# A change to a kernel

A Trainium2 kernel in raw Bass. Each change is traced through the code before it is run; then its result is given, and at the end why.

## The inputs

From the reference program:

~~~python
D_MODEL = 1024
BATCH = 1
SEQ = 2048
DEPTH = 1
CHUNK = 64
Q_BLOCK = 128
MLA_HEADS = 8
MLA_NOPE = 64
MLA_ROPE = 32
MLA_V = 64
MLA_Q_RANK = 256
MLA_KV_RANK = 128
ROPE_THETA = 10000.0
D_MLA = MLA_HEADS * MLA_V
HG_HEADS = 4
HG_DK = 128
HG_DV = 128
D_HG = HG_HEADS * HG_DV
D_MIX = D_MLA + D_HG
IN_SIZES = (MLA_Q_RANK, MLA_KV_RANK, MLA_ROPE, HG_HEADS * HG_DK, HG_HEADS * HG_DV, HG_HEADS * HG_DK, HG_HEADS * HG_DV)
IN_COLS = sum(IN_SIZES)
N_GROUPS = 4
EXPERTS_PER_GROUP = 8
N_EXPERTS = N_GROUPS * EXPERTS_PER_GROUP
TOP_K = 2
D_EXPERT = 512
MOE_BLOCK = 128
RMS_EPS = 1e-6
LN_EPS = 1e-5
ALPHA = (2.0 * DEPTH) ** 0.25
BETA = (8.0 * DEPTH) ** -0.25
kernel_name = "hybrid_mla_hgrn2_hiermoe_deepnorm"
~~~

The reference program's inputs, by name, type and shape:

~~~text
x: float32 [1, 2048, 1024]
positions: int32 [1, 2048]
w_in: float32 [1, 1024, 2464]
q_norm_g: float32 [1, 256]
w_uq: float32 [1, 256, 768]
kv_norm_g: float32 [1, 128]
w_ukv: float32 [1, 128, 1024]
mla_out_g: float32 [1, 512]
hg_lb_logits: float32 [2, 512]
hg_norm_g: float32 [1, 128]
w_out: float32 [1, 1024, 1024]
ln1_g: float32 [1, 1024]
ln1_b: float32 [1, 1024]
w_router_group: float32 [1, 1024, 4]
b_router_group: float32 [1, 4]
w_router_expert: float32 [1, 1024, 32]
b_router_expert: float32 [1, 32]
w1: float32 [1, 32, 1024, 512]
w3: float32 [1, 32, 1024, 512]
w2: float32 [1, 32, 512, 1024]
ln2_g: float32 [1, 1024]
ln2_b: float32 [1, 1024]
~~~

## The kernel

This version passes the check below. Parts that the changes do not touch are left out, as marked.

~~~python
from contextlib import ExitStack
import numpy as np
import concourse.bass as bass
from concourse import mybir
F32 = mybir.dt.float32
I32 = mybir.dt.int32
U32 = mybir.dt.uint32
F32R = mybir.dt.float32r
ALU = mybir.AluOpType
ACT = mybir.ActivationFunctionType
AX = mybir.AxisListType.X
P = 128
SEQ, DM = 2048, 1024
KT = DM // P
# ... lines 15 to 21 left out
NT = SEQ // P
# ... lines 23 to 25 left out
NB = (SEQ * 2 + NE * (P - 1)) // P
FIELD = 64
LEAST = SEQ * 2 // P
NBP = NB + 3
SPAN = 256
NS = SEQ // SPAN
C = 32
NC = SPAN // C
TAIL_AT = SEQ - SPAN
# ... lines 35 to 53 left out
        self.op, self.cell, self.sem = op, cell, sem
# ... lines 55 to 64 left out
def shape_constants():
# ... lines 66 to 79 left out
    col[:, C_PAD] = SEQ + 1 + s
# ... lines 81 to 113 left out
def phase_a(nc, t, d):
    with ExitStack() as ctx:
        sb = lambda name, shape, dt=F32: ctx.enter_context(nc.sbuf_tensor(name, shape, dt))
        sems = []
        def sem(name):
            sems.append(nc.alloc_semaphore(name))
            return sems[-1]
        psum = lambda name: ctx.enter_context(nc.psum_tensor(name, [P, 512], F32))
# ... lines 122 to 163 left out
        r_ready = sem("r_ready"); r_turned = sem("r_turned"); r_out = sem("r_out"); c_steps = sem("c_steps"); stored = sem("r_stored")
# ... lines 165 to 180 left out
        with nc.Block() as block:
            @block.sync
            def _(sp):
                def store(m):
                    sp.wait_ge(r_out, m * 2 + 2)
                    sp.dma_start(rT[:, :, bass.ds(m * SPAN, SPAN)], ot[:]).then_inc(stored, 16)
# ... lines 187 to 215 left out
                sp.dma_start(pos_i, d["positions"].broadcast_to([P, SEQ])).then_inc(pos_loaded, 16)
# ... lines 217 to 227 left out
                sp.wait_ge(stored, 16 * NS)
# ... lines 229 to 385 left out
            def _(act):
# ... lines 387 to 417 left out
                def span(m, last):
# ... lines 419 to 462 left out
                    since(act, stored, m * 16)
# ... lines 464 to 700 left out
def phase_b(nc, t, d):
    with ExitStack() as ctx:
        sb = lambda name, shape, dt=F32: ctx.enter_context(nc.sbuf_tensor(name, shape, dt))
        sem = lambda name: ctx.enter_context(nc.semaphore(name))
        psum = lambda name, n=512: ctx.enter_context(nc.psum_tensor(name, [P, n], F32))
# ... lines 706 to 708 left out
        qT = sb("qT", [P, 2, SEQ])
        kT = sb("kT", [P, 4, SEQ])
        vs = sb("v_split", [P, 3, NT, 2 * VD], F32R)
        pr = [t["krp"]] + [sb(f"pr{i}", [P, SEQ]) for i in range(3)]
# ... lines 713 to 738 left out
        with nc.Block() as block:
# ... lines 740 to 930 left out
            def _(v):
                at = slice(TAIL_AT, SEQ)
# ... lines 933 to 1053 left out
        self.eng, self.sem, self.base, self.n = eng, sem, base, 0
# ... lines 1055 to 1058 left out
def phase_c(nc, t, d):
    with ExitStack() as ctx:
        sb = lambda name, shape, dt=F32: ctx.enter_context(nc.sbuf_tensor(name, shape, dt))
        sem = lambda name: ctx.enter_context(nc.semaphore(name))
        psum = lambda name, n=512: ctx.enter_context(nc.psum_tensor(name, [P, n], F32))
        wr, rb, ga = (t[n] for n in ("wr", "rb", "ga"))
        g1 = sb("g1", [P, DM]); b1 = sb("b1", [P, DM])
        c_loaded = sem("c_loaded")
        wh = sb("wo_hi", [P, KT, DM], F32R); wl = sb("wo_lo", [P, KT, DM], F32R)
        rts = sb("rts", [P, 4, 2 * P])
        rh = sb("rts_hi", [P, 2, 4, P], F32R); rl = sb("rts_lo", [P, 2, 4, P], F32R)
        xs = sb("xs", [P, 2, DM])
# ... lines 1071 to 1075 left out
        hp = sb("hp", [P, 2, DM])
# ... lines 1077 to 1088 left out
        normed = sem("normed"); h_steps = sem("h_steps"); h_ready = sem("h_ready"); stored = [sem("h_stored0"), sem("h_stored1")]
# ... lines 1090 to 1100 left out
        zd = d["z"][0:SEQ].rearrange("(s i p) n -> s i p n", p=P, i=2)
# ... lines 1102 to 1111 left out
        with nc.Block() as block:
            @block.sync
            def _(sp):
# ... lines 1115 to 1126 left out
                sp.dma_start(g1[:], d["ln1_g"].broadcast_to([P, DM])).then_inc(g_loaded, 16)
                sp.dma_start(b1[:], d["ln1_b"].broadcast_to([P, DM])).then_inc(g_loaded, 16)
                for name in ("rows", "before", "token"):
                    sp.dma_start(t[name][:], d[name]).then_inc(r_consts, 16)
                def step(m, last):
# ... lines 1132 to 1134 left out
                    for i in range(2):
# ... lines 1136 to 1141 left out
                        sp.dma_start(hd[m, i], hp[:, i]).then_inc(stored[i], 16)
                        sp.dma_start(zd[m, i], hp[:, i]).then_inc(stored[i], 16)
# ... lines 1144 to 1146 left out
                for i in range(2):
                    sp.wait_ge(stored[i], 32 * STEPS)
# ... lines 1149 to 1284 left out
            def _(v):
# ... lines 1286 to 1303 left out
                def step(m, first, last):
# ... lines 1305 to 1312 left out
                    for i in range(2):
                        v.wait_ge(mixed, m * 2 + 1 + i)
                        v.wait_ge(x_loaded, m * 16 + 16)
                        if not first:
                            v.wait_ge(stored[i], m * 32)
# ... lines 1318 to 1369 left out
def phase_d(nc, t, d):
    with ExitStack() as ctx:
        sb = lambda name, shape, dt=F32: ctx.enter_context(nc.sbuf_tensor(name, shape, dt))
        sem = lambda name: ctx.enter_context(nc.semaphore(name))
# ... lines 1374 to 1384 left out
        rk = ctx.enter_context(nc.psum_tensor("dW", [P, 2, LATE, NE], F32))
        tk = ctx.enter_context(nc.psum_tensor("dT", [P, 512], F32))
        sh = ctx.enter_context(nc.psum_tensor("dS", [P, 512], F32))
        xr = ctx.enter_context(nc.psum_tensor("dX", [P, 512], F32))
# ... lines 1389 to 1393 left out
        with nc.Block() as block:
# ... lines 1395 to 1440 left out
                step(v.tensor_scalar(t["last"][:], bend[:, NE - 1:NE], -1.0, None, ALU.add))
# ... lines 1442 to 1490 left out
            def _(sp):
# ... lines 1492 to 1495 left out
                sp.dma_start(d["z"][SEQ:SEQ + P], d["h"][0:P]).then_inc(copied, 16)
                sp.wait_ge(copied, 16)
def phase_e(nc, t, d):
    with ExitStack() as ctx:
        sb = lambda name, shape, dt=F32: ctx.enter_context(nc.sbuf_tensor(name, shape, dt))
        sem = lambda name: ctx.enter_context(nc.semaphore(name))
        psum = lambda name, n=512: ctx.enter_context(nc.psum_tensor(name, [P, n], F32))
        class Weights:
            def __init__(self, name, k, n):
                self.src = d[name][0].rearrange("e (k p) n -> e p k n", p=P)
                self.raw = t[name + "_raw"]
                self.hi = sb(name + "_hi", [P, k, n], F32R) if name != "w2" else t["at_row"][:].rearrange("p a (k b) r -> p (a k) (b r)", k=k // 2)
                self.k = k
                self.loaded = t[name + "_loaded"]
                self.hi_ready, self.lo_ready = sem(name + "_hi_ready"), sem(name + "_lo_ready")
                self.used = sem(name + "_used")
            def words(self, o):
                return self.raw[:, bass.ds((o & 1) * self.k, self.k)]
        w1, w3, w2 = Weights("w1", KT, DE), Weights("w3", KT, DE), Weights("w2", DE // P, DM)
        idx, xg, idx_ready, gathered = t["idx"], t["xg"], t["idx_ready"], t["gathered"]
        sidx = sb("sidx", [P, 1], U32); gcol = sb("gcol", [P, 1])
        spare = t["at_tok"][:].rearrange("p k n r -> p (k n r)")
        xh, xl = (spare[:, i * DM:(i + 1) * DM].rearrange("p (k n) -> p k n", k=KT) for i in range(2))
        uh, ul = (spare[:, 2 * DM + i * DE:2 * DM + (i + 1) * DE].rearrange("p (k n) -> p k n", k=DE // P) for i in range(2))
        up = sb("up", [P, DE])
        y = sb("y", [P, DM])
        X = [psum("eX0"), psum("eX1")]; U = psum("eU"); H1 = psum("eH1"); H3 = psum("eH3"); Y = [psum("eY0"), psum("eY1")]
        x_turned = sem("xg_turned"); xh_ready = sem("xh_ready"); xl_ready = sem("xl_ready")
        silu = sem("silu_done"); gated = sem("gated"); up_turned = sem("up_turned"); uh_ready = sem("uh_ready"); ul_ready = sem("ul_ready")
        y_dve = sem("y_dve"); y_act = sem("y_act"); stored = sem("y_added"); held = t["hold_e"]; gate_ready = sem("gate_ready"); home_ready = sem("home_ready")
        def by_side(eng, b, act):
            if isinstance(b, int):
                act(b & 1)
            else:
                for side in range(2):
                    with eng.If((b & 1) == side):
                        act(side)
        four = lambda a: a.rearrange("p (k n) -> p k n", k=4)
        def cell(eng, name, b):
            low, top = {"ords": (0, NE * (FIELD ** 3 + FIELD ** 2 + FIELD + 1)), "bexp": (0, NE - 1), "last": (LEAST - 1, NB - 1)}[name]
            col = t[name][0:1, b:b + 1] if isinstance(b, int) else t[name][0:1, bass.ds(b, 1)]
            return eng.value_load(col, min_val=low, max_val=top)
        class Order:
            def __init__(self, eng, b):
                word = cell(eng, "ords", b)
                field = lambda n: (word >> (6 * n)) & (FIELD - 1)
                self.after, self.here, self.before, self.before2 = (field(n) for n in (3, 2, 1, 0))
        def blocks(eng, stage):
            last = cell(eng, "last", 0)
            stage(0)
            stage(1)
            with eng.Fori(2, NB) as b:
                with eng.If(b <= last):
                    stage(b)
            return last
        def where_new(eng, o, before, act):
            with eng.If(o > before):
                act(o, before)
        with nc.Block() as block:
            @block.sync
            def _(sp):
                def load(w, b, o, before):
                    e = cell(sp, "bexp", b)
                    def fetch(side):
                        if before is not None:
                            sp.wait_ge(w.hi_ready, before)
                        sp.dma_start(w.raw[:, side * w.k:(side + 1) * w.k].bitcast(F32),
                                     w.src[bass.ds(e, 1)].rearrange("o p k n -> p (o k) n")).then_inc(w.loaded, 16)
                    by_side(sp, o, fetch)
                def other(b, o, before, *ws):
                    where_new(sp, o, before, lambda o, before: [load(w, b, o, before) for w in ws])
                def stage(b):
                    if isinstance(b, int) and b == 0:
                        return
                    order = Order(sp, b)
                    other(b, order.here, order.before, w1, w3)
                    if not isinstance(b, int):
                        other(b - 1, order.before, order.before2, w2)
                for name, src in (("g2", "ln2_g"), ("b2", "ln2_b")):
                    sp.dma_start(t[name][:], d[src].broadcast_to([P, DM])).then_inc(t["ln2_loaded"], 16)
# ... lines 1576 to 1581 stand in the diff
                def gather(b, before):
                    if not isinstance(b, int) or b > 0:
                        pool.wait_ge(gathered, b * 16)
                    if not isinstance(b, int) or b > 1:
                        pool.wait_ge(x_turned, b * 2 - 2)
                    pool.wait_ge(idx_ready, b + 1)
                    hold(nc.gpsimd, before)
                    def fetch(side):
                        nc.gpsimd.indirect_dma_start(out=xg[:, side], out_offset=None, in_=d["h"],
                                                     in_offset=bass.IndirectOffsetOnAxis(ap=idx[:, side:side + 1], axis=0)).then_inc(gathered, 16)
                    by_side(pool, b, fetch)
                def scatter(b, before):
                    pool.wait_ge(home_ready, b + 1)
                    pool.wait_ge(y_dve, b + 1)
                    pool.wait_ge(y_act, b + 1)
                    hold(nc.gpsimd, before)
                    nc.gpsimd.indirect_dma_start(out=d["z"], out_offset=bass.IndirectOffsetOnAxis(ap=sidx[:, 0:1], axis=0),
                                                 in_=y[:], in_offset=None, compute_op=ALU.add).then_inc(stored, 16)
                def stage(b):
                    if not isinstance(b, int) or b > 1:
                        gather(b + 1, b * 2 - 1)
                        scatter(b - 2, b * 2)
                    else:
                        gather(b + 1, b + 1)
                last = blocks(pool, stage)
                scatter(last - 1, last * 2 + 1)
                scatter(last, last * 2 + 2)
                pool.wait_ge(gathered, last * 16 + 32)
                pool.wait_ge(stored, last * 16 + 16)
                hold(nc.gpsimd, last * 2 + 3)
            @block.tensor
            def _(pe):
                def turn_x(b):
                    pe.wait_ge(gathered, b * 16 + 16)
                    if not isinstance(b, int) or b > 0:
                        pe.wait_ge(xh_ready, b * 2)
                        pe.wait_ge(xl_ready, b * 2)
                    def turn(side):
                        for k in range(KT):
                            ins = pe.transpose(X[k // 4][:, (k % 4) * P:(k % 4 + 1) * P], xg[:, side, k * P:(k + 1) * P], t["ident"][:])
                            if k % 4 == 3:
                                ins.then_inc(x_turned, 1)
                    by_side(pe, b, turn)
                def first(b, o):
                    for w, H, free in ((w1, H1, silu), (w3, H3, gated)):
                        if not isinstance(b, int) or b > 0:
                            pe.wait_ge(free, b)
                        pe.wait_ge(w.hi_ready, o)
                        if w is w1:
                            pe.wait_ge(xh_ready, b * 2 + 2)
                            pe.wait_ge(xl_ready, b * 2 + 2)
                        for k in range(KT):
                            pe.matmul(H[:], xh[:, k, :], w.hi[:, k, :], start=(k == 0), stop=False)
                            pe.matmul(H[:], xl[:, k, :], w.hi[:, k, :], start=False, stop=False)
                        pe.wait_ge(w.lo_ready, o)
                        lo = w.words(o)
                        for k in range(KT):
                            ins = pe.matmul(H[:], xh[:, k, :], lo[:, k, :], start=False, stop=(k == KT - 1))
                        ins.then_inc(w.used, 1)
                def second(b, o):
                    if not isinstance(b, int) or b > 0:
                        pe.wait_ge(y_dve, b)
                        pe.wait_ge(y_act, b)
                    pe.wait_ge(uh_ready, b + 1)
                    pe.wait_ge(ul_ready, b + 1)
                    pe.wait_ge(w2.hi_ready, o)
                    K2 = DE // P
                    for half in range(2):
                        at = slice(half * 512, (half + 1) * 512)
                        for k in range(K2):
                            pe.matmul(Y[half][:], uh[:, k, :], w2.hi[:, k, at], start=(k == 0), stop=False)
                            pe.matmul(Y[half][:], ul[:, k, :], w2.hi[:, k, at], start=False, stop=False)
                    pe.wait_ge(w2.lo_ready, o)
                    lo = w2.words(o)
                    for half in range(2):
                        at = slice(half * 512, (half + 1) * 512)
                        for k in range(K2):
                            ins = pe.matmul(Y[half][:], uh[:, k, :], lo[:, k, at], start=False, stop=(k == K2 - 1))
                    ins.then_inc(w2.used, 1)
                def turn_up(b):
# ... lines 1662 to 1694 left out
            def _(act):
# ... lines 1696 to 1701 left out
                def y_part(b):
                    act.wait_ge(w2.used, b + 1)
                    act.wait_ge(gate_ready, b + 1)
                    if not isinstance(b, int) or b > 0:
                        act.wait_ge(stored, b * 16)
                    nc.scalar.activation(y[:, 512:], Y[1][:], ACT.Copy, scale=gcol[:, 0:1]).then_inc(y_act, 1)
                def stage(b):
                    later = not isinstance(b, int) or b > 0
                    order = Order(act, b)
                    act.wait_ge(w1.used, b + 1)
                    if later:
                        act.wait_ge(up_turned, b)
                    nc.scalar.activation(up[:], H1[:], ACT.Silu).then_inc(silu, 1)
                    if later:
                        split_hi(act, w2, b - 1, order.before, order.before2)
                    split_hi(act, w1, b + 1, order.after, order.here)
                    x_part(b + 1)
                    split_hi(act, w3, b + 1, order.after, order.here)
                    if later:
                        y_part(b - 1)
                    act.wait_ge(up_turned, b + 1)
                    if later:
                        act.wait_ge(w2.used, b)
                    nc.scalar.copy(uh, four(U[:])).then_inc(uh_ready, 1)
                split_hi(act, w1, 0)
                x_part(0)
                split_hi(act, w3, 0)
                last = blocks(act, stage)
                order = Order(act, last)
                split_hi(act, w2, last, order.here, order.before)
                y_part(last)
            @block.vector
            def _(v):
                def index(b):
                    if not isinstance(b, int) or b > 1:
                        v.wait_ge(gathered, b * 16 - 16)
                    v.tensor_scalar(idx[:, bass.ds(b & 1, 1)], t["tok"][:, bass.ds(b, 1)], 0.0, None, ALU.add).then_inc(idx_ready, 1)
                def x_part(b):
                    for n in range(2):
                        v.wait_ge(xh_ready, b * 2 + 1 + n)
                        v.tensor_tensor(xl[:, 4 * n:4 * n + 4, :], four(X[n][:]), xh[:, 4 * n:4 * n + 4, :].bitcast(F32),
                                        ALU.subtract).then_inc(xl_ready, 1)
                def y_part(b):
                    v.wait_ge(w2.used, b + 1)
                    if not isinstance(b, int) or b > 0:
                        v.wait_ge(stored, b * 16)
                    v.tensor_scalar(sidx[:], t["home"][:, bass.ds(b, 1)], 0.0, None, ALU.add).then_inc(home_ready, 1)
                    v.wait_ge(gate_ready, b + 1)
                    v.tensor_scalar(y[:, 0:512], Y[0][:], gcol[:, 0:1], None, ALU.mult).then_inc(y_dve, 1)
                def gate(b):
                    if not isinstance(b, int) or b > 0:
                        v.wait_ge(y_act, b)
                        v.wait_ge(y_dve, b)
                    v.tensor_scalar(gcol[:], t["share"][:, bass.ds(b, 1)], 1.0, None, ALU.mult).then_inc(gate_ready, 1)
                def stage(b):
                    later = not isinstance(b, int) or b > 0
                    order = Order(v, b)
                    index(b + 2)
                    if later:
                        gate(b - 1)
                        split_lo(v, w2, b - 1, order.before, order.before2)
                    v.wait_ge(silu, b + 1)
                    v.wait_ge(w3.used, b + 1)
                    v.tensor_tensor(up[:], up[:], H3[:], ALU.mult).then_inc(gated, 1)
                    x_part(b + 1)
                    split_lo(v, w1, b + 1, order.after, order.here)
                    if later:
                        y_part(b - 1)
                    v.wait_ge(uh_ready, b + 1)
                    v.tensor_tensor(ul, four(U[:]), uh.bitcast(F32), ALU.subtract).then_inc(ul_ready, 1)
                    split_lo(v, w3, b + 1, order.after, order.here)
                index(1)
                x_part(0)
                split_lo(v, w1, 0)
                split_lo(v, w3, 0)
                last = blocks(v, stage)
                order = Order(v, last)
                gate(last)
                split_lo(v, w2, last, order.here, order.before)
                y_part(last)
def phase_f(nc, t, d):
    with ExitStack() as ctx:
# ... lines 1784 to 1804 stand in the diff
                sp.wait_ge(stored, 16 * NT)
            @block.gpsimd
            def _(pool):
                pool.wait_ge(loaded, 32)
                for i in range(0, NT, 2):
                    pool.wait_ge(scaled, i + 1)
                    nc.gpsimd.tensor_tensor(z[:, i], z[:, i], b2[:], ALU.add).then_inc(done, 1)
            @block.scalar
            def _(act):
                def take_root(i):
                    act.wait_ge(aggr, i + 1)
                    nc.scalar.activation(sd[:, i:i + 1], mv[:, i, 1:2], ACT.Sqrt, bias=t["cols"][:, C_ZEPS:C_ZEPS + 1]).then_inc(root, 1)
                def norm(i):
                    act.wait_ge(factored, i * 2 + 2)
                    nc.scalar.activation(z[:, i], z[:, i], ACT.Identity, scale=rstd[:, i:i + 1], bias=nmr[:, i:i + 1]).then_inc(normed, 1)
                def add_up(i):
                    act.wait_ge(z_loaded[i], 16)
                    if i > 1:
                        act.wait_ge(sums, i - 1)
                    nc.scalar.activation(junk[:], z[:, i], ACT.Copy, accum_out=s1[:, i:i + 1]).then_inc(sums, 1)
                    act.wait_ge(sums, i)
                    nc.scalar.activation(junk[:], z[:, i], ACT.Square, accum_out=s2[:, i:i + 1]).then_inc(sums, 1)
                add_up(1)
                take_root(0)
                take_root(1)
                for i in range(0, NT, 2):
                    norm(i)
                    if i + 2 < NT:
                        add_up(i + 3)
                        take_root(i + 2)
                    norm(i + 1)
                    if i + 2 < NT:
                        take_root(i + 3)
            @block.vector
            def _(v):
                hold = Hold("memset", t["cell"], held_v)
                def moment(i):
                    mean, var = mv[:, i, 0:1], mv[:, i, 1:2]
                    v.wait_ge(sums, i + 1)
                    v.tensor_scalar(mean, s1[:, i:i + 1], 1.0 / DM, None, ALU.mult).then_inc(moments, 1)
                    v.wait_ge(moments, i)
                    v.tensor_scalar(s1[:, i:i + 1], mean, mean, None, ALU.mult).then_inc(moments, 1)
                    v.wait_ge(moments, i + 1)
                    v.tensor_scalar(var, s2[:, i:i + 1], 1.0 / DM, s1[:, i:i + 1], ALU.mult, ALU.subtract).then_inc(aggr, 1)
                def measure(i):
                    if odd(i):
                        return moment(i)
                    v.wait_ge(z_loaded[i], 16)
                    for half in range(2):
                        v.bn_stats(st[:, i, half], z[:, i, half * 512:(half + 1) * 512]).then_inc(stats, 1)
                    v.wait_ge(stats, i + 2)
                    hold(v, i // 2)
                    v.bn_aggr(mv[:, i], st[:, i]).then_inc(aggr, 1)
                def factors(i):
                    v.wait_ge(root, i + 1)
                    v.reciprocal(rstd[:, i:i + 1], sd[:, i:i + 1]).then_inc(factored, 1)
                    v.wait_ge(factored, i * 2 + 1)
                    v.tensor_scalar(nmr[:, i:i + 1], mv[:, i, 0:1], rstd[:, i:i + 1], -1.0, ALU.mult, ALU.mult).then_inc(factored, 1)
                def gain(i):
                    v.wait_ge(normed, i + 1)
                    v.tensor_tensor(z[:, i], z[:, i], g2[:], ALU.mult).then_inc(scaled, 1)
                    if odd(i):
                        v.wait_ge(scaled, i + 1)
                        v.tensor_tensor(z[:, i], z[:, i], b2[:], ALU.add).then_inc(done_dve, 1)
                v.wait_ge(loaded, 32)
                measure(0)
                moment(1)
                factors(0)
                factors(1)
                for i in range(0, NT, 2):
                    gain(i)
                    if i + 2 < NT:
                        measure(i + 2)
                        moment(i + 3)
                        factors(i + 2)
                    gain(i + 1)
                    if i + 2 < NT:
                        factors(i + 3)
def build(nc, d):
    with ExitStack() as ctx:
        t = {}
        def keep(ctx, name, shape, dt=F32):
            t[name] = ctx.enter_context(nc.sbuf_tensor(name, shape, dt))
        for name in ("ident", "fold", "causal", "ones"):
            keep(ctx, name, [P, P])
        keep(ctx, "stack", [P, VD])
        keep(ctx, "cols", [P, 8])
        keep(ctx, "cell", [P, 8])
        keep(ctx, "lg", [P, NT, NG + NE])
        t["w_in_loaded"] = [ctx.enter_context(nc.semaphore(f"w_in_loaded{i}")) for i in range(len(W_PARTS) + 2)]
        t["x_loaded"] = ctx.enter_context(nc.semaphore("x_loaded"))
        with ExitStack() as attn:
            part = [P, KT, D_HG]
            with ExitStack() as early:
                for name in ("wi_lo", "wi_hi", "wq_lo"):
                    keep(early, name, part, F32R)
            keep(attn, "cqn", [P, 2, SEQ])
            for name in ("ckvn", "krp", "trig", "turns"):
                keep(attn, name, [P, SEQ])
            t["late_raw"] = t["turns"][:, 0:3 * SPAN].rearrange("p (n s) -> p n s", n=3)
            t["late_root"] = t["turns"][:, 3 * SPAN:5 * SPAN].rearrange("p (n s) -> p n s", n=2)
            for name, n in (("gq", 2), ("gkv", 1)):
                keep(attn, name, [P, n])
            with ExitStack() as proj:
                with ExitStack() as early:
                    for name in ("wq_hi", "wg_lo", "wg_hi"):
                        keep(early, name, part, F32R)
                keep(proj, "pos_i", [P, 2, SEQ], I32)
                keep(proj, "xT1_hi", [P, KT, SPAN], F32R)
                keep(proj, "xT1_lo", [P, KT, SPAN], F32R)
                for name, n in (("cqr", 3), ("csq", 3), ("crs", 2)):
                    keep(proj, name, [P, 2, n, SPAN])
                for name in ("wf_lo", "wf_hi"):
                    keep(proj, name, part, F32R)
                t["w_lo"] = {w: t[f"w{w}_lo"] for w in "fiqg"}
                t["w_hi"] = {w: t[f"w{w}_hi"] for w in "fiqg"}
                t["restart"] = t["lg"][:].rearrange("p a b -> p (a b)")[:, SPAN:2 * SPAN]
                keep(proj, "xt", [P, 2, DM])
                for name, n in (("ghg", 1), ("lb", HG), ("oml", HG), ("noml", HG)):
                    keep(proj, name, [P, n])
                phase_a(nc, t, d)
            phase_b(nc, t, d)
        route_and_experts(nc, t, d)
def route_and_experts(nc, t, d):
    with ExitStack() as ctx:
        def keep(ctx, name, shape, dt=F32):
            t[name] = ctx.enter_context(nc.sbuf_tensor(name, shape, dt))
        for name, dt in (("share", F32), ("home", I32), ("tok", I32), ("bexp", I32), ("ords", I32)):
            keep(ctx, name, [P, NBP], dt)
        keep(ctx, "last", [P, 1], I32)
        keep(ctx, "idx", [P, 2], U32)
        for name in ("ln2_loaded", "idx_ready", "gathered", "hold_e", "w1_loaded", "w3_loaded", "w2_loaded"):
            t[name] = ctx.enter_context(nc.semaphore(name))
        for name, shape in (("rows", [3 * NE + P]), ("before", [P]), ("token", [NT]), ("carry", [NE]), ("gexp", [NT, NG]), ("de", [NT]),
                            ("oh", [2, NT, NE]), ("q", [2, NT]), ("wr", [KT, NG + NE]), ("rb", [NG + NE]), ("ga", [4])):
            keep(ctx, name, [P] + shape)
        for name in ("at_row", "at_tok"):
            keep(ctx, name, [P, 2, NT, P], F32R)
# ... lines 1943 to 1948 stand in the diff
            keep(experts, "xg", [P, 2, DM])
            phase_d(nc, t, d)
            phase_e(nc, t, d)
        phase_f(nc, t, d)
INPUTS = ("x", "positions", "w_in", "q_norm_g", "w_uq", "kv_norm_g", "w_ukv", "mla_out_g", "hg_lb_logits", "hg_norm_g",
          "w_out", "ln1_g", "ln1_b", "w_router", "b_router", "w1", "w3", "w2", "ln2_g", "ln2_b")
SCRATCH = (("xT", (NS, 2, P, KT, SPAN), F32), ("rT", (D_HG, SEQ), F32), ("a", (SEQ, HEADS * VD), F32), ("h", (SEQ, DM), F32), ("z", (SEQ + P, DM), F32))
def kernel(**inputs):
    import concourse.bacc as bacc
    from concourse.bass_utils import run_bass_kernel_spmd as run
    laid = lay_out(inputs)
    arrays = {n: laid[n] for n in INPUTS}
    arrays.update(shape_constants())
    arrays = {"in_" + n: np.ascontiguousarray(a) for n, a in arrays.items()}
    nc = bacc.Bacc("TRN2", target_bir_lowering=False, num_devices=1)
    d = {n[3:]: nc.dram_tensor(n, a.shape, mybir.dt.from_np(a.dtype), kind="ExternalInput").ap() for n, a in arrays.items()}
    for name, shape, dt in SCRATCH:
        d[name] = nc.dram_tensor("scratch_" + name, shape, dt, kind="Internal").ap()
    d["out"] = nc.dram_tensor("out", (1, SEQ, DM), F32, kind="ExternalOutput").ap()
    build(nc, d)
    r = run(nc, [arrays], core_ids=[0])
    return r.results[0]["out"]
~~~

## The check

Each version is built for the chip and then run in the instruction-level simulator with its race detector on. The run must end, and the outputs must be finite and agree with the reference within bounds. A version can fail by a data race, a semaphore race, a deadlock, NaN or inf, wrong values, a read of memory that it has not written, or a refusal by the build. The simulator fills memory that was never written with NaN and refuses most reads of bytes that still belong to an earlier tile.

## Change 1, to the kernel above

~~~diff
--- before.py
+++ after.py
@@ -1576,6 +1576,9 @@
                 last = blocks(sp, stage)
                 order = Order(sp, last)
                 other(last, order.here, order.before, w2)
+                sp.wait_ge(stored, last * 16 + 16)
+                for i in range(NT):
+                    sp.dma_start(t["fz"][:, i], d["z"][i * P:(i + 1) * P]).then_inc(t["z_loaded"][i], 16)
             @block.gpsimd
             def _(pool):
                 hold = Hold("add", t["cell"], held)
@@ -1784,21 +1787,19 @@
         sb = lambda name, shape, dt=F32: ctx.enter_context(nc.sbuf_tensor(name, shape, dt))
         sem = lambda name: ctx.enter_context(nc.semaphore(name))
         g2, b2, loaded = t["g2"], t["b2"], t["ln2_loaded"]
-        z = sb("fz", [P, NT, DM])
+        sb("fz_room", [P, NT, DM])
+        z = t["fz"]
         st = sb("fst", [P, NT, 2, 6]); mv = sb("fmv", [P, NT, 2]); sd = sb("fsd", [P, NT]); rstd = sb("frstd", [P, NT]); nmr = sb("fnmr", [P, NT])
         junk = sb("fjunk", [P, DM]); s1 = sb("fs1", [P, NT]); s2 = sb("fs2", [P, NT])
         odd = lambda i: i % 2 == 1
         sums = sem("f_sums"); moments = sem("f_moments"); done_dve = sem("f_done_dve")
-        z_loaded = [sem(f"f_z{i}") for i in range(NT)]
+        z_loaded = t["z_loaded"]
         stats = sem("f_stats"); aggr = sem("f_aggr"); root = sem("f_root"); factored = sem("f_factored")
         normed = sem("f_normed"); scaled = sem("f_scaled"); done = sem("f_done"); stored = sem("f_stored"); held_v = sem("hold_fv")
-        zd = d["z"][0:SEQ].rearrange("(i p) n -> i p n", p=P)
         od = d["out"][0].rearrange("(i p) n -> i p n", p=P)
         with nc.Block() as block:
             @block.sync
             def _(sp):
-                for i in range(NT):
-                    sp.dma_start(z[:, i], zd[i]).then_inc(z_loaded[i], 16)
                 for i in range(NT):
                     sp.wait_ge(done_dve if odd(i) else done, i // 2 + 1)
                     sp.dma_start(od[i], z[:, i]).then_inc(stored, 16)
@@ -1943,6 +1944,9 @@
         phase_c(nc, t, d)
         for name in ("g2", "b2"):
             keep(ctx, name, [P, DM])
+        t["z_loaded"] = [ctx.enter_context(nc.semaphore(f"f_z{i}")) for i in range(NT)]
+        with ExitStack() as norm:
+            keep(norm, "fz", [P, NT, DM])
         with ExitStack() as experts:
             for name, k, n in (("w1", KT, DE), ("w3", KT, DE), ("w2", DE // P, DM)):
                 keep(experts, name + "_raw", [P, 2 * k, n], F32R)
~~~

### Trace

1. Hunks in order. (a) Phase E, SP queue: after the last `w2` load, a wait on `stored` ("y_added"), then 16 DMAs from `d["z"]` into `t["fz"][:, i]`, each adding 16 to `z_loaded[i]`. (b) Phase F: `fz` becomes `fz_room`, `z` becomes `t["fz"]`, `z_loaded` comes from `t`, and `zd` goes. (c) Phase F's SP loses its 16 loads. (d) `route_and_experts`: 16 semaphores in `ctx`, and `fz` kept in a stack `norm` that closes before `experts` opens.

2. Where does `fz` lie? It takes 16 × 1024 × 4 = 65536 bytes per partition, after `b2`. `norm` closes with only that line inside, so its space is free again. `experts` then keeps `w1_raw` [P, 16, 512], 32768 bytes, and `w3_raw`, 32768 bytes, then `w2_raw` and `xg`. With space taken in stack order, `fz` covers exactly `w1_raw` and `w3_raw`, not `w2_raw`, `xg` or phase E's own buffers. The released-handle idiom already appears: `wi_lo` is kept in `early`, closed, and read later through `t["w_lo"]`.

3. Does phase F protect the range? `experts` is closed when phase F starts, so the top is again after `b2`; `fz_room`, the first `sb` there, has the same shape and takes the same 65536 bytes. `fst`, `fmv`, `fjunk`, `fs1` follow it. No phase F scratch lands in `z`.

4. May the SP reach the new wait for ever? `blocks(sp, stage)` returns `last`, and the final `w2` load is issued first. `scatter(last, ...)` raises `stored` after `y_dve` and `y_act`; those need loads already issued, none behind the new wait. With last = 40 the target is 656: scatters 0..40 give 41 × 16 = 656. The pool waits for the same sum. No cycle.

5. Does the count mean that every scatter landed? `y_part(b)` waits `stored` at `b * 16` on ACT and DVE before rewriting `y`, so scatter b follows completion of scatter b−1. Only one is in flight: b = 0 ends at 16, b = 1 at 32, b = last at the target. The Trainium skill's DMA page says that the full 16 means all data landed, so the DRAM reads of `z` are ordered after the last accumulate. Phase C's plain writes of `z` are closed by `sp.wait_ge(stored[i], 32 * STEPS)`.

6. Could a reader or writer still be in `w1_raw` or `w3_raw`? PE issues `first(last)` before `second(last)`, judging by the dependencies: `second` needs `uh_ready`, hence `up`, hence `silu` and `gated` from H1 and H3. Its lo reads end in `w.used`. ACT's `silu` waits `w1.used`, DVE's `gated` waits `w3.used`, and the last `y_part` waits `w2.used`. The chain to `y_dve`, `y_act`, the scatter and `stored` covers these reads. The in-place lo writes precede PE's `wait_ge(w.lo_ready, o)`; the raw reads for hi precede `hi_ready`.

7. Does a prefetch for block last+1 touch the raw words? SP loads `w1` and `w3` in stages up to `last`. ACT's and DVE's splits for b+1 go by `order.after` against `order.here`; at `last` a larger `after` would need a load that SP never issues. The code making `ords` and the split helpers are left out; the printed loads show no transfer beyond `last`. The remaining gather for last+1 writes `xg`, outside `fz`.

8. Do the moved loads keep their consumers' waits? Even tiles: `measure(i)` waits `z_loaded[i]` at 16. Odd tiles: `add_up(i)` waits the same. The later `norm`, `gain`, pool add and store follow through `aggr`, `root`, `factored`, `normed`, `scaled`. Each semaphore gets one DMA, 16, met only by that. The transfers may cross the phase boundary, as `ln2_loaded` does, and `z_loaded` lives in `ctx` beyond phase F.

9. Legality: source and destination are both [128, 1024] F32, DRAM to SBUF, on SP, no cast. For i = 15 rows 1920..2047 are read, inside SEQ. `zd` was used only by the removed loop. Phase E now holds 16 more semaphores; its 22 printed plus 7 shared plus these stay below the 256 on the core, of which some are reserved.

10. Forecast: the riskiest access is the DMA over `w1_raw` and `w3_raw` while phase E is ending; `sp.wait_ge(stored, last * 16 + 16)` closes it through the last scatter. What stays open is stack-like placement and the unseen order words. A pass is expected.

Verdict before the run: it passes the check (chance of passing: 86 in 100).

### Result

The version passed the check.

## Why change 1 passed

A near version read memory that it had not written, or went out of bounds:

~~~text
RuntimeError: Attempt to read data for sbuf tensor fz_kept (id: 178) accessed memory that's potentially conflicting with
  - fz (line 1931, 
~~~

From that version to this one:

~~~diff
--- before.py
+++ after.py
@@ -1788,5 +1788,6 @@
         sem = lambda name: ctx.enter_context(nc.semaphore(name))
         g2, b2, loaded = t["g2"], t["b2"], t["ln2_loaded"]
-        z = sb("fz_kept", [P, NT, DM])
+        sb("fz_room", [P, NT, DM])
+        z = t["fz"]
         st = sb("fst", [P, NT, 2, 6]); mv = sb("fmv", [P, NT, 2]); sd = sb("fsd", [P, NT]); rstd = sb("frstd", [P, NT]); nmr = sb("fnmr", [P, NT])
         junk = sb("fjunk", [P, DM]); s1 = sb("fs1", [P, NT]); s2 = sb("fs2", [P, NT])
~~~

The place where it could most easily have broken is the name under which phase F reads the bytes that phase E's SP queue loads. Those DMAs write `t["fz"][:, i]`, a tensor whose stack `norm` closes before `experts` opens.

In the near version phase F read through `z = sb("fz_kept", [P, NT, DM])`, a second tensor over the same space. The simulator refused the read: `fz_kept` "accessed memory that's potentially conflicting with" `fz`. The bytes had been written as `fz`, so under the new name they still belonged to another tensor. That rule comes from the message and the check's statement on bytes of an earlier tile.

Here `z = t["fz"]` makes reader and writer use one handle, and `sb("fz_room", [P, NT, DM])` is never accessed; it only holds the 65536 bytes per partition so that `fst`, `fmv` and `fjunk` are placed elsewhere.

Order is kept by `sp.wait_ge(stored, last * 16 + 16)`. The last scatter follows `y_dve` and `y_act`, which follow the last uses of `w1` and `w3`, whose raw buffers `fz` likely overlays. Each tile's reader waits for 16 on its own `z_loaded[i]`.

On a chip. No chip run of this version is shown, and a pass in the simulator leaves that open.

The trace in hindsight. The forecast was right. Steps 2 and 3 decided it: the space is placed in stack order, and `fz_room` covers it while `z` keeps the handle `fz`. They argued placement and an idiom, and did not state the naming rule that the near version's message shows.

Step 9's count "its 22 printed plus 7 shared" holds: phase E's printed lines create 9 semaphores in the three `Weights` and 13 more, so 22; the 7 shared are right, and the sum with the 16 new ones leaves room below the 256 on the core, of which some are reserved.

Step 7 rested on left-out lines, the split helpers and the code that makes `ords`. The pass settles, for the checker on this input, the doubts about stack placement and a late access to the raw words.

To carry over. When a load is moved ahead of the phase that owns its buffer, check that the later reads use the same tensor handle as the load, that a same-sized allocation keeps scratch off it, and that the load waits for the last user of the overlaid bytes.
